# A change to a kernel

A Trainium2 kernel in raw Bass. Each change is traced through the code before it is run; then its result is given, and at the end why.

## The inputs

From the reference program:

~~~python
D_MODEL = 1024
BATCH = 1
SEQ = 2048
DEPTH = 2
DEC_BATCH = 8
DEC_SEQ = 1
PAST_LEN = 4096
PAGE_SIZE = 128
N_EVEN = (DEPTH + 1) // 2
N_ODD = DEPTH // 2
D_MIX = D_MODEL
D_A = D_MIX // 2
HD_A = 64
H_A = D_A // HD_A
R_W = 64
R_A = 64
D_B = D_MIX - D_A
S5_GROUP = 16
G_B = D_B // S5_GROUP
P_B = 64
D_C = D_MIX // 2
HD_C = 64
H_C = D_C // HD_C
Q_BLOCK = 128
SB_BIAS_HI = 4.0
SB_BIAS_LO = 8.0
D_D = D_MIX - D_C
H_D = 4
DV_D = D_D // H_D
DK_D = DV_D // 2
R_G = 16
GLA_TAU = 16.0
GLA_CHUNK = 64
N_SHIFT = 3 * D_A + R_W + R_A
N_PROJ_E = N_SHIFT + D_A + 2 * D_B
N_PROJ_O = 4 * D_C + 2 * H_D * DK_D + D_D + R_G + D_D
DEEPNORM_ALPHA = (2.0 * DEPTH) ** 0.25
DEEPNORM_BETA = (8.0 * DEPTH) ** -0.25
LN_EPS = 1e-5
GN_EPS = 64e-5
RMS_EPS = 1e-5
kernel_name = 'hybrid_rwkv7_s5_stickbreak_gla_decode_step'
~~~

The reference program's inputs, by name, type and shape:

~~~text
x_prompt: float32 [1, 2048, 1024]
x_sample: float32 [8, 1, 1024]
state_rwkv: float32 [1, 8, 8, 64, 64]
state_shift: float32 [1, 8, 1664]
state_s5_re: float32 [1, 8, 32, 64]
state_s5_im: float32 [1, 8, 32, 64]
cache_k: float32 [1, 320, 128, 8, 64]
cache_v: float32 [1, 320, 128, 8, 64]
state_gla: float32 [1, 8, 4, 64, 128]
page_table: int32 [8, 32]
ln_g: float32 [2, 1024]
ln_b: float32 [2, 1024]
w_in_e: float32 [1, 1024, 3200]
mu_shift: float32 [1, 1664]
rwkv_w0: float32 [1, 512]
rwkv_w2: float32 [1, 64, 512]
rwkv_a0: float32 [1, 512]
rwkv_a2: float32 [1, 64, 512]
rwkv_k_k: float32 [1, 512]
rwkv_k_a: float32 [1, 512]
rwkv_r_k: float32 [1, 8, 64]
rwkv_gn_g: float32 [1, 512]
rwkv_gn_b: float32 [1, 512]
s5_lambda_re: float32 [1, 32, 64]
s5_lambda_im: float32 [1, 32, 64]
s5_log_dt: float32 [1, 32]
s5_b_re: float32 [1, 32, 64, 16]
s5_b_im: float32 [1, 32, 64, 16]
s5_c_re: float32 [1, 32, 16, 64]
s5_c_im: float32 [1, 32, 16, 64]
s5_d: float32 [1, 512]
s5_glu_w: float32 [1, 512, 512]
s5_glu_b: float32 [1, 512]
w_out_e: float32 [1, 1024, 1024]
w_in_o: float32 [1, 1024, 3600]
sb_bias: float32 [1, 8]
gla_alpha_w: float32 [1, 16, 256]
gla_alpha_b: float32 [1, 256]
gla_gn_g: float32 [1, 512]
w_out_o: float32 [1, 1024, 1024]
~~~

## The kernel

This version passes the check below. Parts that the changes do not touch are left out, as marked.

~~~python
from contextlib import ExitStack
import numpy as np
import concourse.bass as bass
from concourse import mybir
F32 = mybir.dt.float32
I32 = mybir.dt.int32
F32R = mybir.dt.float32r
ALU = mybir.AluOpType
ACT = mybir.ActivationFunctionType
AX = mybir.AxisListType
P = 128
D = 1024
KT = D // P
SEQ = 2048
NS = 8
COLS = SEQ + NS
TT = SEQ // P
CH = 64
NCH = SEQ // CH
PAGES = 32
BLK = 412
NBLK = -(-COLS // BLK)
# ... lines 23 to 47 left out
    def sb(self, name, shape, dt=F32):
        return self.ctx.enter_context(self.nc.sbuf_tensor(f"{self.name}_{name}", shape, dt))
# ... lines 50 to 58 left out
def low_part(eng, low, x, hi):
    return eng.tensor_tensor(low.bitcast(F32R), x, hi, ALU.subtract)
# ... lines 61 to 65 left out
def project_u(nc, x, w, out, out_s):
    W, NB = 512, 4
    with Stage(nc, "pu") as s:
        wr, wh, wl = (s.sb(n, [P, KT, W]) for n in ("w", "w_high", "w_low"))
# ... lines 70 to 73 left out
        w_in, x0_in = ([s.sem(f"{n}{k}") for k in range(KT)] for n in ("w_in", "x0_in"))
        x_in = [s.sem("x_in0"), s.sem("x_in1")]
        s_in, w_high, w_low, x0_high, x0_low, x_high, x_low, s_high, s_low, acc_done, acc_ev, o_st = (s.sem(n) for n in (
# ... lines 77 to 83 left out
        def _(sp):
            for k in range(KT):
                sp.dma_start(wr[:, k, :], w[:, k, :]).then_inc(w_in[k], 16)
# ... lines 87 to 96 left out
        def _(pool):
            for k in range(KT):
                pool.wait_ge(w_high, k + 1)
                low_part(pool, wl[:, k], wr[:, k], wh[:, k]).then_inc(w_low, 1)
            for b in (1, 2, 3):
                pool.wait_ge(x_high, b)
                low_part(pool, flat(xl, b % 2), flat(xr, b % 2), flat(xh, b % 2)).then_inc(x_low, 1)
        @block.vector
        def _(dve):
            for k in range(KT):
# ... lines 107 to 109 left out
                low_part(dve, xl[:, 0, k], xr[:, 0, k], xh[:, 0, k]).then_inc(x0_low, 1)
            for b in (1, 2, 3):
# ... lines 112 to 115 left out
                if b == 1:
# ... lines 117 to 119 left out
                    low_part(dve, sl[:, :, :], sr[:, :, :], sh[:, :, :]).then_inc(s_low, 1)
        @block.tensor
        def _(pe):
            part = lambda t, k, n: t[:, k, n * P:(n + 1) * P]
            for k in range(KT):
                pe.wait_ge(w_low, k + 1)
# ... lines 126 to 142 left out
            for k in range(KT):
                mm = product(pe, acc[0][0:NS, :], (sh[:, k, :], sl[:, k, :]), (wh[:, k], wl[:, k]), k == 0, k == KT - 1)
            mm.then_inc(acc_done, 1)
        @block.scalar
        def _(act):
            for k in range(KT):
                act.wait_ge(w_in[k], 16)
                act.copy(wh[:, k].bitcast(F32R), wr[:, k]).then_inc(w_high, 1)
            for i in range(4 * NB + 1):
                b, n = divmod(i, 4)
                rows = P if b < NB else NS
# ... lines 154 to 156 left out
                act.copy(ot[0:rows, n, :], acc[b % 2 * 4 + n][0:rows, :]).then_inc(acc_ev, 1)
                act.wait_ge(acc_ev, i + 1)
                dst = out[n, :, cols(b)] if b < NB else out_s
                act.dma_start(dst, ot[0:rows, n, :]).then_inc(slot[n], 16)
            for n in range(4):
                act.wait_ge(slot[n], 16 * (NB + (n == 0)))
class Tail:
    W2, NB = 256, SEQ // 256
    def __init__(self, nc, name, even, src, w, x_res, gain, shift, const, y_tok, xT_out):
        self.even, self.src, self.w, self.x_res, self.gain, self.shift = even, src, w, x_res, gain, shift
# ... lines 167 to 173 stand in the diff
            self.g, self.b = sb("gain", [P, D]), sb("shift", [P, D])
            self.st, self.mv, self.sd = two("stats", [P, 2, 6]), two("mean_var", [P, 2]), two("std", [P, 2])
            self.gate, self.rs = two("gate", [P, 4, self.W2]), sb("rstd", [P, 4, self.W2])
            self.ones, self.eps, self.leps = sb("ones", [P, P]), sb("eps", [P, 1]), sb("ln_eps", [P, 1])
            if even:
                self.gate_b, self.bonus, self.yb = (two(n, [P, 4, self.W2]) for n in ("gate_b", "bonus", "yb"))
                self.sig, self.gw, self.gb = sb("sig", [P, 4, self.W2]), sb("glu_w", [P, 4, 512]), sb("glu_b", [P, 4])
                self.pr, self.idt, self.yT = sb("prm", [P, 4, 10]), sb("ident", [P, P]), two("yT", [P, KT, P])
# ... lines 182 to 185 left out
            self.pb = [s.ps(f"part{n}", [P, 512]) for n in range(3)]
            self.w_in = [s.sem(f"w_in{k}") for k in range(KT)]
            self.w_low = [s.sem("w_low_even"), s.sem("w_low_odd")]
            self.CST_B = 48 if even else 16
            self.cst_b = s.sem("cst_b")
            (self.w_high, self.cst, self.lnc, self.eset, self.p_pe, self.p_ev, self.silu, self.sq, self.sig_ok, self.half,
             self.rstd, self.own, self.cat_ok, self.c_high, self.c_low, self.acc_pe, self.acc_ev, self.var, self.std0,
             self.std, self.y_ok, self.tr_pe, self.yT_ok) = (s.sem(n) for n in (
                 "w_high", "cst", "lnc", "eset", "p_pe", "p_ev", "silu", "sq", "sig", "half", "rstd", "own", "cat_ok",
# ... lines 195 to 197 left out
            self.UNITS = 6 if even else 2
# ... lines 199 to 208 left out
    def rows(self, t):
        return P if t < TT else NS
    def loaded(self, b):
        return 16 * sum((8 if n < self.NB else 5) if self.even else 3 for n in range(b % 2, b + 1, 2))
    def flat(self, t, w):
        return t[:, :, 0:w]
    def sync(self, sp):
        def load(b):
            q, c, w = b % 2, self.cols(b), self.width(b)
            def get(dst, src):
                sp.dma_start(dst, src).then_inc(self.b_in[q], 16)
# ... lines 220 to 223 left out
            if self.even:
                y_a, bonus, gate_a, y_b, gate_b = self.src
                get(self.cb[q][:, 0:4, 0:w], y_a[:, :, c])
                get(self.gate[q][:, :, 0:w], tiles(gate_a))
# ... lines 228 to 236 left out
            else:
                cat, o_d, gate = self.src
                get(self.cb[q][:, 4:8, 0:w], tiles(o_d))
# ... lines 240 to 248 stand in the diff
            sp.dma_start(self.xr[t % 2][0:self.rows(t), :], self.x_res[t * P:t * P + self.rows(t), :]
                         ).then_inc(self.r_in[t % 2], 16)
        sp.dma_start(self.ones[:, :], self.const["bones"] if self.even else self.const["all_ones"]).then_inc(self.cst, 16)
        load(0)
        if not self.even:
            maps = [(self.gn[:, :], self.const["gla_gn"])]
        else:
            maps = [(self.gw[:, :, :], self.const["glu_w"]), (self.gb[:, :], self.const["glu_b"]),
# ... lines 257 to 268 stand in the diff
        residual(0)
        residual(1)
        for b in range(self.NB):
# ... lines 272 to 276 left out
    def tensor(self, pe):
        def part(b, n, ready, step):
# ... lines 279 to 282 left out
        def sums(b, n, x, i):
# ... lines 284 to 287 left out
            part(b, n, None, step)
        def front(b):
            q, w = b % 2, self.width(b)
            if not self.even:
# ... lines 292 to 297 left out
            if b == 0:
                pe.wait_ge(self.cst_b, self.CST_B)
# ... lines 300 to 308 left out
        def back(b):
            if b == 0:
                pe.wait_ge(self.cst, 16)
            pe.wait_ge(self.sq, b + 1)
            for i in (0, 1):
                sums(b, self.UNITS - 2 + i, self.rs, i)
        def tile(t, halves=(0, 1)):
            h, r = t % 2, slice(0, self.rows(t))
            pe.wait_ge(self.c_low, t + 1)
            if t == 0 and 0 in halves:
                for k in range(KT):
                    pe.wait_ge(self.w_low[k % 2], k // 2 + 1)
# ... lines 321 to 325 left out
            for q in halves if t else ():
# ... lines 327 to 329 left out
                for k in range(KT):
                    mm = product(pe, self.acc[u % 3][r, :], (self.ch[h][:, k, r], self.cl[h][:, k, r]),
                                 (self.wh[:, k, c], self.wl[:, k, c]), k == 0, k == KT - 1)
                mm.then_inc(self.acc_pe, 1)
        def turned(t):
            if not self.even or t < 0:
                return
            h, n = t % 2, self.rows(t)
# ... lines 338 to 342 left out
            for k in range(KT):
                mm = pe.transpose(self.tr[:, k // 4, (k % 4) * P:(k % 4) * P + n], self.y[h][0:n, k * P:(k + 1) * P],
                                  self.idt[0:n, 0:n])
            mm.then_inc(self.tr_pe, 1)
        front(0)
        back(0)
        for b in range(self.NB):
            front(b + 1)
            tile(2 * b, (0,))
            back(b + 1)
# ... lines 353 to 356 left out
        tile(TT)
        turned(TT - 1)
        turned(TT)
# ... lines 360 to 374 stand in the diff
            low(t)
    def scalar(self, act):
        def weights(k):
# ... lines 378 to 388 stand in the diff
            if b:
                act.wait_ge(self.cat_ok, b)
            part = self.cb[q][:, 0:4, 0:w] if self.even else self.cb[q][:, 4:8, 0:w]
            act.activation(self.rs[:, :, 0:w], part, ACT.Square).then_inc(self.sq, 1)
            if self.even:
                for n in range(4):
                    u = 6 * b + 2 + n // 2
                    act.wait_ge(self.p_pe, u + 1)
                    o = act.activation(self.sig[:, n, 0:w], self.pb[u % 3][:, n % 2 * w:(n % 2 + 1) * w], ACT.Sigmoid,
                                       bias=self.gb[:, n:n + 1])
                    o.then_inc(self.p_ev if n % 2 else self.sig_ok, 1)
        def back(b):
            w = self.width(b)
            act.preload_act_table_set(LN_EXP)
            for i in (0, 1):
                u = (b + 1) * self.UNITS - 2 + i
                act.wait_ge(self.p_pe, u + 1)
                act.activation(self.rs[:, 2 * i:2 * i + 2, 0:w],
                               self.pb[u % 3][:, 0:2 * w].rearrange("p (k c) -> p k c", k=2), ACT.Ln,
# ... lines 408 to 413 stand in the diff
                act.preload_act_table_set(LN_EXP)
            act.wait_ge(self.var, t + 1)
            act.activation(self.sd[h][r, 0:1], self.mv[h][r, 1:2], ACT.Ln, bias=self.leps[r, 0:1]).then_inc(self.std0, 1)
            act.wait_ge(self.std0, t + 1)
            act.activation(self.sd[h][r, 1:2], self.sd[h][r, 0:1], ACT.Exp, scale=-0.5).then_inc(self.std, 1)
        def put(t):
            h, n = t % 2, self.rows(t)
            act.wait_ge(self.y_ok, t + 1)
            act.dma_start(self.y_tok[t * P:t * P + n, :], self.y[h][0:n, :]).then_inc(self.y_st[h], 16)
        def put_turned(t):
            h, n = t % 2, self.rows(t)
            if not self.even:
# ... lines 426 to 428 left out
                act.wait_ge(self.yT_st[h], 16 * (t // 2))
            act.copy(self.yT[h][:, :, 0:n], self.tr[:, :, :].rearrange("p q (k c) -> p (q k) c", c=P)[:, :, 0:n]
                     ).then_inc(self.yT_ok, 1)
# ... lines 432 to 442 stand in the diff
            if b:
                norm(2 * b - 1)
            front(b + 1)
            if b:
                put(2 * b - 1)
            back(b + 1)
# ... lines 449 to 459 left out
        for h in (0, 1):
            act.wait_ge(self.y_st[h], 16 * (TT // 2 + 1 - h))
            if self.even:
                act.wait_ge(self.yT_st[h], 16 * (TT // 2 + 1 - h))
    def vector(self, dve):
# ... lines 465 to 471 stand in the diff
            dve.wait_ge(self.p_pe, u + 1)
            if i == 0:
                dve.wait_ge(self.b_in[q], self.loaded(b))
# ... lines 475 to 477 left out
        def unit(b):
# ... lines 479 to 484 left out
            dve.wait_ge(self.silu, 2 * b + 2)
# ... lines 486 to 493 left out
        def scaled(b):
            q, w = b % 2, self.width(b)
            dve.wait_ge(self.rstd, b + 1)
            if self.even:
                t = self.cb[q][:, 0:4, 0:w]
                link(dve.tensor_tensor(t, t, self.rs[:, :, 0:w], ALU.mult))
                for j in range(4):
                    last = dve.tensor_scalar(self.cb[q][:, j, 0:w], self.cb[q][:, j, 0:w], self.pr[:, j, GN_G:GN_G + 1],
                                             self.pr[:, j, GN_B:GN_B + 1], ALU.mult, ALU.add)
                link(last)
                link(dve.tensor_tensor(t, t, self.bonus[q][:, :, 0:w], ALU.add))
            else:
                t = self.cb[q][:, 4:8, 0:w]
                for j in range(4):
                    last = dve.scalar_tensor_tensor(out=self.cb[q][:, 4 + j, 0:w], in0=self.cb[q][:, 4 + j, 0:w],
                                                    scalar=self.gn[:, j:j + 1], in1=self.rs[:, j, 0:w], op0=ALU.mult,
                                                    op1=ALU.mult)
                link(last)
                dve.wait_ge(self.silu, b + 1)
            dve.tensor_tensor(t, t, self.gate[q][:, :, 0:w], ALU.mult).then_inc(self.cat_ok, 1)
        def high(t):
            h, n = t % 2, self.rows(t)
            c = slice(h * P, h * P + n) if t < TT else slice(0, n)
            dve.wait_ge(self.cat_ok, t // 2 + 1)
            if t >= 2:
                dve.wait_ge(self.acc_pe, 2 * t - 2)
            high_part(dve, self.ch[h][:, :, 0:n], self.cb[t // 2 % 2][:, :, c]).then_inc(self.c_high, 1)
        def evict(t, q):
            h, r, u, c = t % 2, slice(0, self.rows(t)), 2 * t + q, slice(q * 512, q * 512 + 512)
            dve.wait_ge(self.acc_pe, u + 1)
            if q == 0:
                dve.wait_ge(self.r_in[h], 16 * (t // 2 + 1))
                if t >= 2:
                    dve.wait_ge(self.y_st[h], 16 * (t // 2))
                    if self.even:
# ... lines 529 to 533 left out
        def spread(t):
            h, r = t % 2, slice(0, self.rows(t))
            dve.bn_aggr(self.mv[h][r, :], self.st[h][r].rearrange("p a b -> p (a b)")).then_inc(self.var, 1)
        def norm(t):
            h, r = t % 2, slice(0, self.rows(t))
# ... lines 539 to 542 left out
            if t == 0:
                dve.wait_ge(self.lnc, 48 if self.even else 32)
            link(dve.tensor_tensor(y, y, self.g[r, :], ALU.mult))
            dve.tensor_tensor(y, y, self.b[r, :], ALU.add).then_inc(self.y_ok, 1)
        dve.memset(self.eps[:, :], GN_EPS if self.even else RMS_EPS).then_inc(self.eset, 1)
        dve.memset(self.leps[:, :], LN_EPS).then_inc(self.eset, 1)
        dve.wait_ge(self.cst_b, self.CST_B)
# ... lines 550 to 561 stand in the diff
            t = 2 * b
            if self.even:
                centre(b + 1, 0)
# ... lines 565 to 567 left out
            if self.even:
                centre(b + 1, 1)
            high(t + 1)
            if b:
                norm(t - 1)
            if self.even:
                unit(b + 1)
            evict(t, 0)
            scaled(b + 1)
            evict(t, 1)
            spread(t)
            high(t + 2)
# ... lines 580 to 588 left out
class Channels:
    PIECES = 4
    def __init__(self, s, xT, w, out, groups, stage, banks):
        self.xT, self.w, self.out, self.groups, self.stage = xT, w, out, groups, stage
        self.xh, self.xl = s.sb("x_high", [P, KT, COLS]), s.sb("x_low", [P, KT, COLS])
        self.wr = s.sb("w", [P, KT * P])
        self.wh, self.wl = s.sb("w_high", [P, 2, KT * P]), s.sb("w_low", [P, 2, KT * P])
# ... lines 596 to 601 left out
        self.w_in, self.w_high, self.w_low = s.sem("w_in"), s.sem("w_high"), s.sem("w_low")
# ... lines 603 to 606 left out
        self.begin = {}
        for t, (i, n, b) in enumerate(self.slot):
            self.begin.setdefault(i, t)
        self.opens = {t: i for i, t in self.begin.items()}
# ... lines 611 to 614 left out
    def load_w(self, eng, i):
        if i:
            eng.wait_ge(self.w_low, i)
        eng.dma_start(self.wr[:, :], self.w[self.groups[i][0]].rearrange("p k c -> p (k c)")).then_inc(self.w_in, 16)
# ... lines 619 to 630 left out
    def split_w(self, eng, i):
        eng.wait_ge(self.w_in, 16 * (i + 1))
        if i >= 2:
            eng.wait_ge(self.done, self.begin[i - 1])
        high_part(eng, self.wh[:, i % 2], self.wr[:, :]).then_inc(self.w_high, 1)
        eng.wait_ge(self.w_high, i + 1)
        low_part(eng, self.wl[:, i % 2], self.wr[:, :], self.wh[:, i % 2]).then_inc(self.w_low, 1)
    def split_x(self, dve, k):
        dve.wait_ge(self.x_in[k], 16)
        high_part(dve, self.xh[:, k, :], self.stage[k % 4]).then_inc(self.x_high[k], 1)
        if k % 3 != 1:
            dve.wait_ge(self.x_high[k], 1)
            low_part(dve, self.xl[:, k, :], self.stage[k % 4], self.xh[:, k, :]).then_inc(self.x_ready[k], 1)
    def low_x(self, pool):
        for k in range(1, KT, 3):
            pool.wait_ge(self.x_high[k], 1)
            low_part(pool, self.xl[:, k, :], self.stage[k % 4], self.xh[:, k, :]).then_inc(self.x_ready[k], 1)
    def part(self, pe, t, k):
# ... lines 649 to 651 left out
    def first(self, pe):
        pe.wait_ge(self.w_low, 1)
# ... lines 654 to 659 left out
    def multiply(self, pe, t):
        if t in self.opens:
            pe.wait_ge(self.w_low, self.opens[t] + 1)
# ... lines 663 to 666 left out
    def evict(self, copy, eng, t, more=()):
# ... lines 668 to 672 left out
        for dst in more:
            copy(dst, bank[:, hi - lo - NS:hi - lo])
        copy(self.ot[:, t % self.PIECES, 0:hi - lo], bank[:, 0:hi - lo]).then_inc(self.evicted, 1)
# ... lines 676 to 681 left out
def project_even(nc, xT, w, z, z_last, mu_low, prm, w2, a2, const, ops, wc, bonus, sample_vecs):
    UNITS = 4 * NRB
    WD = RW + NS
    with Stage(nc, "pe") as s:
        work = s.sb("work", [P, 36 * WD + 3])
        pj = Channels(s, xT, w, z, EVEN_GROUPS, [work[:, n * COLS:(n + 1) * COLS] for n in range(4)], 4)
# ... lines 688 to 698 left out
        low = s.sb("low", [P, COLS])
# ... lines 700 to 702 left out
        ones, idt = s.sb("ones", [P, P]), s.sb("id", [P, P])
# ... lines 704 to 718 left out
        START = {first(n): n for n in range(UNITS)}
        END = {first(n + 1) + 1: n for n in range(UNITS)}
# ... lines 721 to 724 left out
        def _(sp):
            pj.load_w(sp, 0)
            pj.load_x(sp)
            for dst, src in ((pr[:, :, :], prm), (mul[:, :], mu_low), (zl[:, :, :], z_last), (wa[0:64, :], w2[0:64, :]),
                             (wa[64:P, :], a2[64:P, :]), (ones[:, :], const["bones"]), (idt[:, :], const["ident"]),
                             (mask[:, :], const["reset"][:, 0:RW])):
                sp.dma_start(dst, src).then_inc(cst, 16)
# ... lines 732 to 839 left out
        def _(act):
# ... lines 841 to 843 left out
            def decays(n):
# ... lines 845 to 851 left out
                act.activation(al[n % 3][:, 0:w], lora[1][:, 0:w], ACT.Sigmoid,
                               bias=pr[:, j, A0:A0 + 1]).then_inc(lora_ev, 1)
                act.wait_ge(lora_ev, 2 * n + 2)
                act.wait_ge(kp_ok, n)
                act.activation(f[:, 0:w], al[n % 3][:, 0:w], ACT.Identity, scale=pr[:, j, KA_:KA_ + 1],
                               bias=om[:, j, 3:4]).then_inc(f_ok, 1)
# ... lines 858 to 1007 left out
HG = G // 2
TWO_PI = (6.28125, 1.93500518798828125e-3, 3.0199159819e-7)
ROUND = 1.5 * 2.0 ** 23
class StateSpace:
# ... lines 1012 to 1014 left out
        self.u, self.par, self.mats, self.skip, self.const = u, par, mats, skip, const
        self.y, self.fin, self.kept, self.trans, self.lags, self.bx, self.by = y, fin, kept, trans, lags, bx, by
        sb = lambda n, shape: s.sb("s5_" + n, shape)
# ... lines 1018 to 1024 left out
        self.sg, self.idt, self.jm = sb("sgn", [P, 1]), sb("id", [P, P]), sb("jm", [P, P])
# ... lines 1026 to 1177 left out
    def tables(self, dve):
# ... lines 1179 to 1199 left out
        for part in TWO_PI:
            src = c_(TH) if part == TWO_PI[0] else c_(R_)
# ... lines 1202 to 1264 left out
    def trig(self, dve, link, half):
# ... lines 1266 to 1268 left out
        for n in range(8):
            w = 1 << n
            rows = min(HG, 512 // w)
            for a in range(0, HG, rows):
                low, high, r = slice(0, w), slice(w, 2 * w), slice(a, a + rows)
# ... lines 1274 to 1343 left out
def rwkv_chunks(nc, ops, wc, const, y, s_out, space):
    with Stage(nc, "rc") as s_:
# ... lines 1346 to 1369 left out
         s_st) = (s_.sem(n) for n in ("cst", "zero", "m_pe", "m_sb", "x0", "x0_sb", "k_pe", "k_sb", "k_ok", "gh_pe",
                                      "gh_sb", "g5_pe", "rp", "mt", "s_pe", "s_sb", "y_pe", "y_sb", "s_st"))
# ... lines 1372 to 1622 left out
        def _(pool):
            pool.wait_ge(cst, 64)
            def part(c, n):
# ... lines 1626 to 1644 left out
def rwkv_samples(nc, vecs, state, ident, state_out, y):
    BH, VH = NS * 8, 32
    with Stage(nc, "rs") as s:
# ... lines 1648 to 1651 left out
        idt = s.sb("id", [P, P])
# ... lines 1653 to 1655 left out
        rows = [slice(0, 64), slice(64, 128)]
        vals = [slice(0, VH), slice(VH, 2 * VH)]
        @block.sync
        def _(sp):
            for h in (0, 1):
                sp.dma_start(S[rows[h], :, :], state[:, vals[h], :]).then_inc(ready, 16)
                sp.dma_start(vt[rows[h], :, :], vecs.rearrange("n b (h c) -> (b h) n c", c=64)).then_inc(ready, 16)
                sp.dma_start(vv[rows[h], :], vecs[S_V].rearrange("b (h c) -> (b h) c", c=64)[:, vals[h]]).then_inc(ready, 16)
            sp.dma_start(idt[:, :], ident).then_inc(ready, 16)
            sp.wait_ge(own, 7)
            for h in (0, 1):
                sp.dma_start(state_out[:, vals[h], :], S[rows[h], :, :]).then_inc(out, 16)
# ... lines 1668 to 1671 left out
        def _(dve):
# ... lines 1673 to 1686 left out
            for h in (0, 1):
                for e in (0, 1):
                    src = tr[0:VH, e * BH:(e + 1) * BH].rearrange("v (b j h) -> v h j b", j=4, h=2)[:, h]
                    at = 64 * h + VH * e
                    dve.tensor_copy(yc[at:at + VH, :, :], src).then_inc(yc_done, 1)
        @block.tensor
        def _(pe):
            pe.wait_ge(ready, 112)
            pe.wait_ge(y_done, 1)
            pe.transpose(tr[0:VH, 0:P], yt[:, :], idt[:, :]).then_inc(tr_done, 1)
def s5_samples(nc, u, par, h_in, kept_l, kept_m, kept_a, d_row, const, yT, h_out):
    with Stage(nc, "ss") as s:
# ... lines 1699 to 1706 left out
        sg, idt = s.sb("sgn", [P, 1]), s.sb("id", [P, P])
# ... lines 1708 to 1712 left out
        def _(sp):
# ... lines 1714 to 1718 left out
            for dst, src in loads:
                sp.dma_start(dst, src).then_inc(ready, 16)
# ... lines 1721 to 1760 left out
ODD_GROUPS = ([(0, range(NBLK)), (1, range(NBLK)), (2, [NBLK - 1]), (3, [NBLK - 1, *range(NBLK - 1)]),
               (2, range(NBLK - 1))] + [(n, range(NBLK)) for n in range(4, 21)])
HC, DC = 8, 64
CW = HC * DC
CLAMP = 2.0 ** 60
def project_odd(nc, xT, w, z, cache_k, cache_v, table, bias, const, q_rows, cat):
    PAIRS, GROUPS = PAGES // 2, PAGES // 4
    KR, VR = 3, 3
    HR = HC * PAGES
    with Stage(nc, "po") as s:
        work = s.sb("work", [P, KR * 2 * CW + VR * 4 * CW])
        pj = Channels(s, xT, w, z, ODD_GROUPS, [work[:, n * COLS:(n + 1) * COLS] for n in range(4)], 5)
# ... lines 1773 to 1778 left out
        bt, own, idt = s.sb("bias", [P, HC]), s.sb("own", [P, HC]), s.sb("id", [P, P])
# ... lines 1780 to 1784 left out
        (cst, tab, q_tr, q_ev, q_st, set_, prod, k_used, v_used, biased, exp_, cl, ln, spl, tri_pe, own_, arg, att_ok,
         o_ev, o_pe, gate, out, stored) = (s.sem(n) for n in (
# ... lines 1787 to 1792 left out
        START, PER = 16, 10
# ... lines 1794 to 1810 left out
        def _(sp):
# ... lines 1812 to 1814 left out
            for dst, src in ((idt[:, :], const["ident"]), (tri[:, :], const["tri"]), (own[:, :], const["own32"]),
                             (bt[:, :], bias.broadcast_to([P, HC]))):
                sp.dma_start(dst, src).then_inc(cst, 16)
# ... lines 1818 to 1822 left out
            def query(b):
                sp.dma_start(qb[:, b % 2, :], q_rows[b:b + 1, :].broadcast_to([P, CW])).then_inc(qb_in[b % 2], 16)
# ... lines 1825 to 1846 left out
        def _(pe):
# ... lines 1848 to 1869 left out
            for t in range(TAIL):
                if pj.banks <= t < pj.slots:
                    pj.multiply(pe, t)
                if t == Q_AT:
# ... lines 1874 to 1876 left out
                    for n in range(4):
                        mm = pe.transpose(stat[0:NS, n * P:(n + 1) * P], qc[:, n, :], idt[:, :])
# ... lines 1879 to 1882 left out
                    values(g)
                if t - PER - 4 in chain:
                    heads(chain[t - PER - 4])
# ... lines 1886 to 1891 stand in the diff
            for t in range(TAIL):
                if t < pj.slots:
                    i, n, b = pj.slot[t]
                    more = ()
                    if b == NBLK - 1 and n < 4:
                        more = (qc[:, n, :],)
                    if b == NBLK - 1 and 8 <= n < 12:
# ... lines 1899 to 1906 stand in the diff
                for g in at(groups, t - 1):
                    if g + VR < NS * GROUPS:
                        act.wait_ge(v_used, g + 1)
# ... lines 1910 to 1913 left out
                if t - 1 in chain:
                    act.wait_ge(cl, chain[t - 1] + 1)
                    act.wait_ge(tri_pe, chain[t - 1])
                    act.activation(flat(sp_), flat(e), ACT.Ln, bias=1.0).then_inc(ln, 1)
# ... lines 1918 to 1922 left out
            act.activation(gc[:, :, :], gc[:, :, :], ACT.Silu).then_inc(gate, 1)
# ... lines 1924 to 1926 left out
        def _(dve):
# ... lines 1928 to 1952 left out
            def bias_on(b):
                dve.wait_ge(k_used, PAIRS * (b + 1))
                dve.tensor_tensor(zs[b % 2][:, :, :], zs[b % 2][:, :, :], bt[:, :].rearrange("p (h o) -> p h o", o=1)
                                  .broadcast_to([P, HC, PAGES]), ALU.add).then_inc(biased, 1)
# ... lines 1957 to 1995 left out
            dve.wait_ge(gate, 1)
            dve.tensor_tensor(oc[:, :, :].rearrange("p n b -> p (n b)"), outp[:, 0:4 * NS],
                              gc[:, :, :].rearrange("p n b -> p (n b)"), ALU.mult).then_inc(out, 1)
PAIRS = HC // 2
STEPS = [(m, i, g) for m in range(PAIRS) for i in range(TT) for g in range(i // 4, -1, -1)]
FLIP = 3
def stick_prompt(nc, z, v, bias, const, cat):
    with Stage(nc, "sp") as s:
# ... lines 2004 to 2007 left out
        left = [two(f"left{h}", [P, SEQ + 1]) for h in (0, 1)]
        be, att, aT = two("beta", [P, 4, 512]), two("att", [P, 3, 512]), two("aT", [P, 2, 512])
        bt, nbt = s.sb("bias", [P, HC]), s.sb("bias_neg", [P, HC])
        idt, neg = s.sb("id", [P, P]), s.sb("neg", [P, P])
# ... lines 2012 to 2016 left out
        cst, rows, made = s.sem("cst"), s.sem("rows"), s.sem("made")
        kq_in, vg_in, high, split = s.sem("kq_in"), [s.sem("vg_in0"), s.sem("vg_in1")], s.sem("high"), s.sem("split")
        gate, gated, stored = s.sem("gate"), s.sem("gated"), [s.sem("stored0"), s.sem("stored1")]
# ... lines 2020 to 2022 left out
        N = len(STEPS)
        PER = N // PAIRS
        block = s.block()
        width = lambda n: (min(4 * STEPS[n][2] + 3, STEPS[n][1]) - 4 * STEPS[n][2] + 1) * P
        diagonal = lambda n: STEPS[n][2] == STEPS[n][1] // 4
        tile = lambda n: STEPS[n][0] * TT + STEPS[n][1]
# ... lines 2029 to 2043 stand in the diff
                             ).then_inc(vg_in[m % 2], 16)
                sp.dma_start(gt[m % 2][:, :], z[m + 8, :, 0:SEQ]).then_inc(vg_in[m % 2], 16)
            def store(m):
# ... lines 2047 to 2055 left out
                sp.wait_ge(stored[q], 16 * PAIRS // 2)
        @block.tensor
        def _(pe):
            pe.wait_ge(made, 2)
# ... lines 2060 to 2066 stand in the diff
                    pe.wait_ge(sc[1], n - 1)
                cq, ck = slice(i * P, (i + 1) * P), slice(4 * g * P, 4 * g * P + w)
                mm = [None, None]
                for t, (lhs, rhs) in enumerate(((ql, kh), (qh, kl), (qh, kh))):
# ... lines 2071 to 2080 left out
            def flip(n):
                for h in (0, 1):
# ... lines 2083 to 2085 left out
                    for b in range(width(n) // P):
                        mm = pe.transpose(tb[h][:, b * P:(b + 1) * P], att[h][:, n % 3, b * P:(b + 1) * P], idt[:, :])
                    mm.then_inc(t_pe[h], 1)
            def values(n):
# ... lines 2090 to 2092 left out
                if n % PER == 0:
# ... lines 2094 to 2113 left out
        def _(act):
            act.wait_ge(cst, 48)
            act.wait_ge(made, 3)
            def gates(m, half):
                c = slice(half * SEQ // 2, (half + 1) * SEQ // 2)
                act.wait_ge(vg_in[m % 2], 32 * (m // 2 + 1))
                act.wait_ge(split, 8 * (m + 1))
                act.activation(qr[:, c], gt[m % 2][:, c], ACT.Sigmoid).then_inc(gate, 1)
            def beta(n):
                w = width(n)
                for h in (0, 1):
# ... lines 2125 to 2128 left out
                    act.activation(be[h][:, n % 4, 0:w], zb[h][n % 2][:, 0:w], ACT.Sigmoid, scale=DC ** -0.5,
                                   bias=bt[:, head:head + 1]).then_inc(sig[h], 1)
            def keeps(n):
                w = width(n)
                for h in (0, 1):
                    act.wait_ge(sig[h], n + 1)
                    head = 2 * STEPS[n][0] + h
                    act.activation(zb[h][n % 2][:, 0:w], zb[h][n % 2][:, 0:w], ACT.Sigmoid,
                                   scale=-DC ** -0.5, bias=nbt[:, head:head + 1]).then_inc(kept[h], 1)
            def turned(n):
                w = width(n)
                act.wait_ge(t_pe[0], n + 1)
                act.copy(aT[0][:, n % 2, 0:w], tb[0][:, 0:w]).then_inc(t_ev[0], 1)
            for n in range(N + FLIP):
# ... lines 2143 to 2147 left out
                for half in (0, 1):
                    if n == 2 + half:
                        gates(0, half)
                    if n % PER == PER - 12 + half and n // PER + 1 < PAIRS:
# ... lines 2152 to 2166 stand in the diff
                hi, lo, x = ((qh[q], ql[q], qr), (kh[q], kl[q], kr))[which]
                if low:
                    dve.wait_ge(high, 4 * m + 2 * half + which + 1)
                    low_part(dve, lo[:, c], x[:, c], hi[:, c]).then_inc(split, 1)
                else:
                    if part == 0:
                        dve.wait_ge(kq_in, 32 * (m + 1))
                    high_part(dve, hi[:, c], x[:, c]).then_inc(high, 1)
                    dve.sem_inc(split, 1)
            def scan(n):
                w, at = width(n), 512 * STEPS[n][2]
                for h in (0, 1):
                    row = left[h][tile(n) % 2]
# ... lines 2180 to 2183 left out
                    else:
                        start = 1.0
                        if tile(n) >= 2:
                            dve.wait_ge(at_ok[h], END[tile(n) - 2] + 1)
                    dve.tensor_tensor_scan(row[:, at:at + w][:, ::-1], zb[h][n % 2][:, 0:w][:, ::-1],
                                           zero.broadcast_to([P, w]), start, ALU.mult, ALU.add).then_inc(sc[h], 1)
# ... lines 2190 to 2193 left out
            def collect(t):
                m, i = t // TT, t % TT
                c = slice(i * P, (i + 1) * P)
                dve.wait_ge(o_pe, t + 1)
# ... lines 2198 to 2211 stand in the diff
                while done < PAIRS * TT and n >= END[done] + FLIP + 2:
                    collect(done)
                    done += 1
            for t in range(done, PAIRS * TT):
                collect(t)
        @block.gpsimd
        def _(pool):
            def gates(m, half):
# ... lines 2220 to 2225 stand in the diff
                    pool.wait_ge(sc[h], n + 1)
                    if n >= 3:
                        pool.wait_ge(t_pe[h], n - 2)
                    pool.tensor_tensor(att[h][:, n % 3, 0:w], be[h][:, n % 4, 0:w],
                                       left[h][tile(n) % 2][:, at + 1:at + 1 + w], ALU.mult).then_inc(at_ok[h], 1)
                for half in (0, 1):
                    if n == 4 + half:
                        gates(0, half)
                    if n % PER == PER - 10 + half and n // PER + 1 < PAIRS:
                        gates(n // PER + 1, half)
# ... lines 2236 to 2238 left out
def project_values(nc, x, w, out, z, alpha_w, alpha_b, const, ops, wc, sample_vecs):
    GW, FIRST = 448, 3
    NU = 10
    with Stage(nc, "pv") as s:
        wr, wh, wl = (s.sb(n, [P, KT, D]) for n in ("w", "w_high", "w_low"))
        xr, xh, xl = (s.sb(n, [P, 2, KT, P]) for n in ("x", "x_high", "x_low"))
        ot = s.sb("o", [P, 2, D])
# ... lines 2246 to 2249 left out
        wt, bt, nb, idt = s.sb("aw", [P, 256]), s.sb("ab", [P, 2]), s.sb("nb", [P, 2]), s.sb("id", [P, P])
# ... lines 2251 to 2255 left out
        w_in, w_high = [s.sem(f"w_in{k}") for k in range(KT)], s.sem("w_high")
        w_low = [s.sem("w_low_even"), s.sem("w_low_odd")]
# ... lines 2258 to 2263 left out
        rows = lambda t: P if t < TT else NS
# ... lines 2265 to 2268 left out
        def _(sp):
            def tile(t):
                if t >= 2:
                    sp.wait_ge(x_low, t - 1)
                sp.dma_start(xr[:, t % 2, :, 0:rows(t)], x[:, :, t * P:t * P + rows(t)]).then_inc(x_in[t % 2], 16)
# ... lines 2274 to 2286 left out
            for k in range(KT):
                sp.dma_start(wr[:, k, :], w[:, k, :]).then_inc(w_in[k], 16)
            tile(1)
            for dst, src in ((wt[:, :], alpha_w), (bt[:, :], alpha_b), (mask[:, :], const["reset"][:, 0:GW]),
                             (end_mask[:, 0:width(NU - 1)], const["reset"][:, columns(NU // 2 - 1)]),
                             (idt[:, :], const["ident"])):
                sp.dma_start(dst, src).then_inc(cst, 16)
# ... lines 2294 to 2311 left out
        def _(pool):
            def tile(t):
# ... lines 2314 to 2317 left out
                low_part(pool, flat(xl, h), flat(xr, h), flat(xh, h)).then_inc(x_low, 1)
            tile(0)
            for k in range(0, KT, 2):
                pool.wait_ge(w_high, k + 1)
                low_part(pool, wl[:, k], wr[:, k], wh[:, k]).then_inc(w_low[0], 1)
# ... lines 2323 to 2325 left out
        def _(pe):
# ... lines 2327 to 2335 left out
            for k in range(KT):
                pe.wait_ge(w_low[k % 2], k // 2 + 1)
# ... lines 2338 to 2342 left out
            for t in range(1, TT + 1):
                h, r = t % 2, slice(0, rows(t))
                for j in (0, 1):
                    if t == FIRST + NU + 1 + j:
# ... lines 2347 to 2349 left out
                        pe.transpose(trp[:, j, :], vec[:, j].rearrange("p v b -> p (v b)"), idt[:, :]).then_inc(vtr, 1)
# ... lines 2351 to 2362 left out
        def _(act):
            for k in range(KT):
                act.wait_ge(w_in[k], 16)
                act.copy(wh[:, k].bitcast(F32R), wr[:, k]).then_inc(w_high, 1)
            act.preload_act_table_set(LN_EXP)
            def decays(n):
# ... lines 2369 to 2374 left out
                act.activation(l[q][:, 0:w], gb[q][:, 0:w], ACT.Exp, scale=-1.0, bias=nb[:, q:q + 1]).then_inc(e1, 1)
                act.wait_ge(cl, n + 1)
                act.activation(l[q][:, 0:w], l[q][:, 0:w], ACT.Ln, bias=1.0).then_inc(ln, 1)
# ... lines 2378 to 2389 left out
            def store(t):
                act.wait_ge(acc_ev, t + 1)
                act.dma_start(out[t, 0:rows(t), :], ot[0:rows(t), t % 2, :]).then_inc(o_st[t % 2], 16)
            for t in range(TT + 1):
# ... lines 2394 to 2398 left out
                for j in (0, 1):
                    if t == FIRST + NU + 1 + j:
                        act.wait_ge(vtr, j + 1)
                        act.copy(vecT[:, j, :], trp[0:3 * NS, j, :]).then_inc(vst, 1)
# ... lines 2403 to 2406 left out
        def _(dve):
            link = Chain(dve, own)
            def split(t):
# ... lines 2410 to 2455 left out
            for k in range(1, KT, 2):
                dve.wait_ge(w_high, k + 1)
                low_part(dve, wl[:, k], wr[:, k], wh[:, k]).then_inc(w_low[1], 1)
# ... lines 2459 to 2473 left out
def gla_chunks(nc, ops, v, wc, const, o, s_out, vecs, state_in, state_out):
    FL = 4
    BH, KQ = NS * HD, DK // 4
    with Stage(nc, "gc") as s:
# ... lines 2478 to 2482 left out
        mask, idt, wct = s.sb("mask", [P, P]), s.sb("id", [P, P]), s.sb("wc", [P, 2, NCH])
        b_sc, b_kh, b_s, b_o = ([s.ps(f"{n}{q}", [P, 512]) for q in (0, 1)] for n in ("b_sc", "b_kh", "b_s", "b_o"))
        cst, zero, zst, sc_pe, kh_pe, sc_ok, kh_ok, s_pe, s_sb, o_pe, o_ev, s_st = (s.sem(n) for n in (
            "cst", "zero", "zst", "sc_pe", "kh_pe", "sc_ok", "kh_ok", "s_pe", "s_sb", "o_pe", "o_ev", "s_st"))
# ... lines 2487 to 2492 left out
        rows = [slice(BH * n, BH * n + BH) for n in range(4)]
# ... lines 2494 to 2524 left out
        def _(pool):
            for c in range(NCH):
# ... lines 2527 to 2529 left out
                for h in (0, 1):
                    src = v[c // 2, 64 * (c % 2):64 * (c % 2) + 64, 512:1024]
# ... lines 2532 to 2703 left out
    before, upto = same & (t[:, None] < t[None, :]), same & (t[:, None] <= t[None, :])
# ... lines 2705 to 2792 left out
~~~

## The check

Each version is built for the chip and then run in the instruction-level simulator with its race detector on. The run must end, and the outputs must be finite and agree with the reference within bounds. A version can fail by a data race, a semaphore race, a deadlock, NaN or inf, wrong values, a read of memory that it has not written, or a refusal by the build. The simulator fills memory that was never written with NaN and refuses most reads of bytes that still belong to an earlier tile.

## Change 1, to the kernel above

~~~diff
--- before.py
+++ after.py
@@ -167,7 +167,8 @@
         self.const, self.y_tok, self.xT_out = const, y_tok, xT_out
         with Stage(nc, name) as s:
             sb, two = s.sb, lambda n, shape: [s.sb(f"{n}{q}", shape) for q in (0, 1)]
-            self.wr, self.wh, self.wl = sb("w", [P, 4, D]), sb("w_high", [P, KT, D]), sb("w_low", [P, KT, D])
+            self.WB = 4 if even else KT
+            self.wr, self.wh, self.wl = sb("w", [P, self.WB, D]), sb("w_high", [P, KT, D]), sb("w_low", [P, KT, D])
             self.cb = two("cat", [P, KT, self.W2])
             self.ch, self.cl = two("cat_high", [P, KT, P]), two("cat_low", [P, KT, P])
             self.xr, self.y = two("res", [P, D]), two("y", [P, D])
@@ -240,9 +241,9 @@
                 get(self.gate[q][:, :, 0:w], tiles(gate))
                 get(self.cb[q][:, 0:4, 0:w], tiles(cat))
         def weights(k):
-            if k >= 4:
+            if k >= self.WB:
                 sp.wait_ge(self.w_low[k % 2], (k - 4) // 2 + 1)
-            sp.dma_start(self.wr[:, k % 4, :], self.w[:, k, :]).then_inc(self.w_in[k], 16)
+            sp.dma_start(self.wr[:, k % self.WB, :], self.w[:, k, :]).then_inc(self.w_in[k], 16)
         def residual(t):
             if t >= 2:
                 sp.wait_ge(self.acc_ev, 2 * t - 2)
@@ -257,12 +258,12 @@
                     (self.pr[:, :, :], self.const["prm"])]
         for dst, src in maps:
             sp.dma_start(dst, src).then_inc(self.cst_b, 16)
-        for k in range(4):
+        for k in range(self.WB):
             weights(k)
         if self.even:
             sp.dma_start(self.idt[:, :], self.const["ident"]).then_inc(self.lnc, 16)
         load(1)
-        for k in range(4, KT):
+        for k in range(self.WB, KT):
             weights(k)
         for dst, src in ((self.g, self.gain), (self.b, self.shift)):
             sp.dma_start(dst[:, :], src.broadcast_to([P, D])).then_inc(self.lnc, 16)
@@ -360,15 +361,19 @@
     def gpsimd(self, pool):
         def weights(k):
             pool.wait_ge(self.w_high, k + 1)
-            low_part(pool, self.wl[:, k], self.wr[:, k % 4], self.wh[:, k]).then_inc(self.w_low[0], 1)
+            low_part(pool, self.wl[:, k], self.wr[:, k % self.WB], self.wh[:, k]).then_inc(self.w_low[0], 1)
         def low(t):
             h, n = t % 2, self.rows(t)
             c = slice(h * P, h * P + n) if t < TT else slice(0, n)
             pool.wait_ge(self.c_high, t + 1)
             low_part(pool, self.cl[h][:, :, 0:n], self.cb[t // 2 % 2][:, :, c], self.ch[h][:, :, 0:n]).then_inc(self.c_low, 1)
         weights(0)
-        weights(2)
-        low(0)
+        if self.even:
+            weights(2)
+            low(0)
+        else:
+            low(0)
+            weights(2)
         weights(4)
         weights(6)
         for t in range(1, TT + 1):
@@ -378,11 +383,12 @@
             act.wait_ge(self.w_in[k], 16)
             if k >= 4:
                 act.wait_ge(self.w_low[k % 2], (k - 4) // 2 + 1)
-            act.copy(self.wh[:, k].bitcast(F32R), self.wr[:, k % 4]).then_inc(self.w_high, 1)
+            act.copy(self.wh[:, k].bitcast(F32R), self.wr[:, k % self.WB]).then_inc(self.w_high, 1)
         def front(b):
             q, w = b % 2, self.width(b)
             act.wait_ge(self.b_in[q], self.loaded(b))
-            act.activation(self.gate[q][:, :, 0:w], self.gate[q][:, :, 0:w], ACT.Silu).then_inc(self.silu, 1)
+            if b or self.even:
+                act.activation(self.gate[q][:, :, 0:w], self.gate[q][:, :, 0:w], ACT.Silu).then_inc(self.silu, 1)
             if self.even:
                 act.activation(self.gate_b[q][:, :, 0:w], self.gate_b[q][:, :, 0:w], ACT.Silu).then_inc(self.silu, 1)
                 act.wait_ge(self.p_ev, 6 * b + 2)
@@ -408,6 +414,8 @@
                                scale=1.0 / (64 if self.even else DV), bias=self.eps[:, 0:1]).then_inc(self.p_ev, 1)
             act.wait_ge(self.p_ev, (b + 1) * self.UNITS)
             act.activation(self.rs[:, :, 0:w], self.rs[:, :, 0:w], ACT.Exp, scale=-0.5).then_inc(self.rstd, 1)
+            if b == 0 and not self.even:
+                act.activation(self.gate[0][:, :, :], self.gate[0][:, :, :], ACT.Silu).then_inc(self.silu, 1)
         def norm(t):
             h, r = t % 2, slice(0, self.rows(t))
             if t % 2:
@@ -432,11 +440,18 @@
             act.wait_ge(self.yT_ok, t + 1)
             act.dma_start(self.xT_out[:, :, t * P:t * P + n], self.yT[h][:, :, 0:n]).then_inc(self.yT_st[h], 16)
         act.wait_ge(self.eset, 2)
-        act.wait_ge(self.cst_b, self.CST_B)
+        if self.even:
+            act.wait_ge(self.cst_b, self.CST_B)
         front(0)
-        for k in range(4):
-            weights(k)
-        back(0)
+        if not self.even:
+            weights(0)
+            back(0)
+            for k in (1, 2, 3):
+                weights(k)
+        else:
+            for k in range(4):
+                weights(k)
+            back(0)
         for k in range(4, KT):
             weights(k)
         for b in range(self.NB):
@@ -465,7 +480,7 @@
         link = Chain(dve, self.own)
         def weights(k):
             dve.wait_ge(self.w_high, k + 1)
-            low_part(dve, self.wl[:, k], self.wr[:, k % 4], self.wh[:, k]).then_inc(self.w_low[1], 1)
+            low_part(dve, self.wl[:, k], self.wr[:, k % self.WB], self.wh[:, k]).then_inc(self.w_low[1], 1)
         def centre(b, i):
             q, w = b % 2, self.width(b)
             u = 6 * b + i
@@ -550,12 +565,16 @@
         if self.even:
             centre(0, 0)
             centre(0, 1)
-        weights(1)
-        weights(3)
-        if self.even:
+            weights(1)
+            weights(3)
             unit(0)
-        scaled(0)
-        high(0)
+            scaled(0)
+            high(0)
+        else:
+            scaled(0)
+            high(0)
+            weights(1)
+            weights(3)
         weights(5)
         weights(7)
         for b in range(self.NB):
@@ -1886,6 +1905,7 @@
         @block.scalar
         def _(act):
             act.preload_act_table_set(LN_EXP)
+            pj.load_w(act, 1)
             act.wait_ge(tab, 16)
             def values(g):
                 load_pages(act, vp[:, g % VR], cache_v, g // GROUPS, g % GROUPS * 4, v_in[g % VR])
@@ -1899,8 +1919,10 @@
                         more = (gc[:, n - 8, :],)
                     pj.evict(act.copy, act, t, more)
                     pj.store(act, t)
-                    if t in pj.opens and i + 1 < len(ODD_GROUPS):
+                    if t in pj.opens and 0 < i < len(ODD_GROUPS) - 1 and i != 2:
                         pj.load_w(act, i + 1)
+                    if t == pj.begin[1] + 3:
+                        pj.load_w(act, 3)
                 if t == PAGES_AT:
                     for g in range(VR):
                         values(g)
@@ -2029,15 +2051,15 @@
         END = {tile(n): n for n in range(N)}
         @block.sync
         def _(sp):
-            sp.dma_start(idt[:, :], const["ident"]).then_inc(cst, 16)
-            sp.dma_start(neg[:, :], const["neg"]).then_inc(cst, 16)
-            sp.dma_start(bt[:, :], bias.broadcast_to([P, HC])).then_inc(cst, 16)
             def load(m):
                 if m:
                     sp.wait_ge(split, 8 * m)
                     sp.wait_ge(gated, 2 * m)
                 sp.dma_start(kr[:, :], z[m + 4, :, 0:SEQ]).then_inc(kq_in, 16)
                 sp.dma_start(qr[:, :], z[m, :, 0:SEQ]).then_inc(kq_in, 16)
+                if m == 0:
+                    for dst, src in ((idt, const["ident"]), (neg, const["neg"]), (bt, bias.broadcast_to([P, HC]))):
+                        sp.dma_start(dst[:, :], src).then_inc(cst, 16)
                 if m > 1:
                     sp.wait_ge(stored[m % 2], 16 * (m // 2))
                 sp.dma_start(vt[m % 2][:, :, :], v[0:TT, :, m * P:(m + 1) * P].rearrange("t p c -> p t c")
@@ -2060,7 +2082,11 @@
             def scores(n):
                 m, i, g = STEPS[n]
                 q, w, b = m % 2, width(n), n % 2
-                if n % PER == 0:
+                if n == 0:
+                    pe.wait_ge(split, 4)
+                elif n == END[7] + 1:
+                    pe.wait_ge(split, 8)
+                elif n % PER == 0:
                     pe.wait_ge(split, 8 * (m + 1))
                 if n >= 2:
                     pe.wait_ge(sc[0], n - 1)
@@ -2152,15 +2178,11 @@
                         gates(n // PER + 1, half)
         @block.vector
         def _(dve):
-            for h in (0, 1):
-                for q in (0, 1):
-                    dve.memset(left[h][q][:, :], 1.0).then_inc(rows, 1)
             dve.memset(zero, 0.0).then_inc(rows, 1)
             dve.wait_ge(cst, 48)
             high_part(dve, idr[:, :], idt[:, :]).then_inc(made, 1)
             high_part(dve, negr[:, :], neg[:, :]).then_inc(made, 1)
             dve.tensor_scalar(nbt[:, :], bt[:, :], -1.0, None, ALU.mult).then_inc(made, 1)
-            dve.wait_ge(rows, 5)
             def splits(m, part):
                 half, low, which = part // 4, part % 4 // 2, part % 2
                 c, q = slice(half * SEQ // 2, (half + 1) * SEQ // 2), m % 2
@@ -2198,14 +2220,17 @@
                 if i == 0:
                     dve.wait_ge(gated, 2 * (m + 1))
                 dve.tensor_tensor(gt[m % 2][:, c], ob[t % 2][:, 0:P], gt[m % 2][:, c], ALU.mult).then_inc(o_ev, 1)
-            for part in range(8):
+            for part in range(4):
                 splits(0, part)
+            dve.wait_ge(rows, 5)
             done = 0
             for n in range(N + FLIP + 2):
                 if 0 <= n - FLIP < N:
                     turned(n - FLIP)
                 if n < N:
                     scan(n)
+                if n < 4:
+                    splits(0, 4 + n)
                 at = n % PER - (PER - 22)
                 if 0 <= at < 8 and n // PER + 1 < PAIRS:
                     splits(n // PER + 1, at)
@@ -2220,6 +2245,9 @@
                 c = slice(half * SEQ // 2, (half + 1) * SEQ // 2)
                 pool.wait_ge(gate, 2 * m + half + 1)
                 pool.tensor_tensor(gt[m % 2][:, c], gt[m % 2][:, c], qr[:, c], ALU.mult).then_inc(gated, 1)
+            for q in (0, 1):
+                for h in (0, 1):
+                    pool.memset(left[h][q][:, :], 1.0).then_inc(rows, 1)
             for n in range(N):
                 w, at = width(n), 512 * STEPS[n][2]
                 for h in (0, 1):
~~~

### Trace

1. The diff, hunk by hunk.
 - Tail init: `WB` is 4 (even) or 8 (odd), and sizes `wr`.
 - Tail sync: weight slots are `k % WB`, the reuse wait applies from `k >= WB`, and the load order around `load(1)` moves.
 - Tail gpsimd: when odd, `low(0)` precedes `weights(2)`.
 - Tail scalar: slot index; odd `Silu` for b=0 moves into `back(0)` (`silu`, `gate[0]`); the odd `cst_b` wait goes; `back(0)` follows `weights(0)`.
 - Tail vector: when odd, `scaled(0)` and `high(0)` precede `weights(1)` and `weights(3)`.
 - project_odd scalar: `load_w(act, 1)` moves to the start, group 3 loads at `begin[1] + 3`, others as before (`w_in`, `w_low`, `wr`).
 - stick_prompt sync: constants (`cst`) come after the kr/qr loads.
 - stick_prompt tensor: waits split 4 at n=0 and split 8 at `END[7] + 1`.
 - stick_prompt vector: memsets of `left` are removed, four parts are split before the loop, four inside it; the `rows` wait moves.
 - stick_prompt gpsimd: four memsets of `left` with `rows`.

2. Space for the odd Tail. `wr`, `wh` and `wl` take 32 KiB each, 96. `cat` adds 16, `ch` and `cl` 16, `res` and `y` 16, gain and shift 8, gate 8, `rs` 4, ones 0.5: about 164.5 KiB plus small tensors. The Trainium skill's SBUF page gives about 208 KiB usable, so it fits.

3. Odd Tail weights. SP issues k = 0..7 into eight distinct slots, so no reuse wait is needed. ACT for k=4 still waits `w_low[0]` >= 1, for k=5 `w_low[1]` >= 1, for k=6 and 7 values of 2. Can these cycle with the new orders? ACT runs front(0), weights(0), back(0), weights(1..3). `back(0)` needs PE sums from `sq`, which front(0) gives. DVE `scaled(0)` needs `rstd` 1 and `silu` 1, both from back(0). Then `high(0)` gives `c_high` 1, Pool's `low(0)` proceeds, Pool weights(2) needs `w_high` 3 from ACT's weights(2), and DVE weights(1), weights(3) need 2 and 4. All precede ACT's weights(4). No cycle in the printed lines.

4. Does `silu` keep its count? Odd: b=0 raises it to 1 in back(0), front(1) to 2; `scaled(b)` waits b+1. `gate[0]` is loaded before, by `act.wait_ge(self.b_in[q], self.loaded(b))` in front(0), and W2 equals the full width. The removed `cst_b` wait on ACT protected `gb`, used only when even; `eps` is covered by `eset`, and `gn` is read by DVE after its own `cst_b` wait. The even branch keeps its order.

5. project_odd. NBLK = 5, so group starts are 0, 5, 10, 11, 16, 20. `load_w(act, 1)` waits `w_low` 1, given by splitting group 0, whose load is described in `load_w`. At t=5 group 2 loads, at t=8 group 3, at t=11 group 4. The load at t=8 waits `w_low` 3; `split_w(2)` needs `w_in` 48 (issued at t=5) and `done` >= 5, reached before slot 8 is evicted. Each load still follows the last reader of `wr`. The position of `split_w` on its engine is left out; nothing printed contradicts it.

6. stick_prompt, constants and `rows`. `cst` still reaches 48, since `load(0)`'s constants have no wait in front of them. `rows` reaches 5 from one DVE and four Pool memsets; Pool memsets on SBUF are legal, and they wait on nothing. DVE waits for 5 before its first scan. Closed.

7. stick_prompt, data covered by split 4. Parts 0 and 1 are high halves of q and k, columns 0..1023; parts 2 and 3 the low ones. PER = 4+8+12+16 = 40. Steps for i = 0..7 number 4+8 = 12, so `END[7] + 1` is 12. Query and key columns for n = 0..11 stay below 1024. Low part `which` waits for `high` >= `which + 1`, so a split value of 4 also means both high parts are finished. PE is covered.

8. Who else waits on `split`? ACT's gates: `act.wait_ge(split, 8 * (m + 1))`, and the ACT loop calls `gates(0, half)` at `n == 2 + half`. Those lines are not in the diff. For half 1 the wait is real: gates writes the columns of `qr` that parts 4 and 6 read.

9. When does `split` reach 8 now? DVE by hand:
 - before the loop: parts 0..3, split = 4.
 - n=0: scan(0), part 4, split 5.
 - n=1: scan(1), part 5, split 6.
 - n=2: scan(2), part 6, split 7.
 - n=3: turned(0), scan(3), then part 7, split 8.
 So part 7 sits behind scan(3) in DVE's program order.

10. What does scan(3) need? It reads `zb[h][3 % 2]`, the PSUM bank that PE fills in scores(3) and ACT's `keeps(3)` rewrites with its sigmoid, signalled by `kept`. The wait line itself lies among the left-out lines, but the read is of what `keeps` writes, so the operand cannot be right without it.

11. Could ACT have run keeps(3) before gates(0, 0)? Nothing stands between the def of `turned` and `for n in range(N + FLIP)`, so there is no prologue; the range of N + FLIP fits beta(n), keeps(n) and turned(n - FLIP) in trip n. The five lines at the top of the loop are left out. In trip 2, keeps(2) has been issued at most, then ACT stops at split >= 8 with split at 7. Running further ahead would need two steps in one trip, which the loop bound gives no sign of.

12. The cycle: ACT, trip 2, waits for split 8; split 8 needs DVE part 7; part 7 follows scan(3); scan(3) needs keeps(3), which ACT issues in trip 3. Before the change all eight parts preceded the loop, so split was already 8 at that wait. Even if part 6 and scan(2) finish quickly, no schedule breaks this. Pool `gates` and PE's step 12 wait lie further on.

13. Could `sem_inc(split, 1)` for part 4 pass ahead of part 3's completion? It is behind scan(0), which follows PE's wait for split 4. No early increment.

14. Weighing: Tail and project_odd close on their printed lines, save hidden positions. The stick_prompt cycle is met on every schedule at n = 2 to 3 and outranks the rest. The forecast is a deadlock, with ACT held at split 8 while DVE waits for keeps(3).

Verdict before the run: it deadlocks (chance of passing: 4 in 100).

### Result

The version deadlocked.

~~~text
DeadlockException: Deadlock detected!
simulate(): machine quiescent with 15 timeline(s) still parked — deadlock:
  Core 0: DVE waits for ACT, ACT waits for DVE.
  Core 0: DVE is stuck at I-43006 (EventSemaphore, just before kernel.py:2210): sp_kept0 (Sem116) is 3 and must be >= 4. ACT I-41062 (Activation, kernel.py:2162) would add 1, but comes 3 instructions after I-41056, where ACT is stuck; 156 more instructions would add to it.
  Core 0: ACT is stuck at I-41056 (Activation, kernel.py:2147): sp_split (Sem107) is 7 and must be 
~~~

## Trying a fix

Step 12 found this cycle. ACT at I-41056 holds sp_split at 7, needing part 7 for 8; DVE at I-43006 holds sp_kept0 at 3, needing keeps(3). Parts 4 to 7 must therefore all precede scan(2), without moving ACT's gates.

~~~diff
--- before.py
+++ after.py
@@ -2230,6 +2230,7 @@
                 if n < N:
                     scan(n)
-                if n < 4:
-                    splits(0, 4 + n)
+                if n < 2:
+                    splits(0, 4 + 2 * n)
+                    splits(0, 5 + 2 * n)
                 at = n % PER - (PER - 22)
                 if 0 <= at < 8 and n // PER + 1 < PAIRS:
~~~

DVE now brings split to 8 after scan(1). The message shows sp_kept0 at 3 while ACT was held, so scan(1) needs nothing beyond the held activation, and parts 6 and 7 wait only for `high` 3 and 4. All eight parts remain, each once, and part 4 still follows PE's wait for 4. No space is added. The remaining risk is a race or a stall in the reordered odd Tail, part of which is left out. Chance of passing: 88 in 100.

The patched version passed the check.

The run confirms that the cycle is gone and that the patched version agrees with the reference; it was not run on a chip. The patch cures the fault and keeps four parts inside the loop, but gives up their spread over four trips. The cause's "must therefore all precede scan(2)" is too strong: part 7 has only to precede `scan(3)`, so parts 6 and 7 could both follow `scan(2)`. No hunk was tested alone.

## Why change 1 failed

The deciding rule comes from the code: a wait on one engine must not need an increment that its own later instruction enables. Before the change, all eight parts stood in front of DVE's loop, so none depended on a scan. A chip would hang too (not run): these are the kernel's own semaphore waits, and the Trainium skill's "Debugging Trainium Hangs" names unsatisfiable waits as a usual cause.

The trace in hindsight. The forecast was right. Steps 9 and 12 decided it, and both hold.

Step 10 inferred the `kept` wait and step 11 the position of `keeps(n)` in trip n from left-out lines; the message bears out both. Step 5 left open where `split_w` stands; the patched version's pass removes the doubt of a stall there in the simulator.

To carry over. When work that raises a counting semaphore is moved from before a loop into its trips, find every wait on that semaphore on other engines, by trip, and check that the increments it needs do not stand behind a step that the waiting engine enables only after that wait.
